# A change to a kernel

A Trainium2 kernel in raw Bass. Each change is traced through the code before it is run; then its result is given, and at the end why.

## The inputs

From the reference program:

~~~python
D_MODEL = 1024
BATCH = 1
SEQ = 512
DEPTH = 2
GRID_W = 64
NA_HEADS = 8
NA_HEAD_DIM = 64
NA_WIN_ROWS = 8
NA_WIN_COLS = 16
MLA_HEADS = 8
MLA_Q_RANK = 256
MLA_KV_RANK = 128
MLA_NOPE_DIM = 64
MLA_ROPE_DIM = 32
MLA_V_DIM = 64
ROPE_THETA = 10000.0
D_FF = 4 * D_MODEL
Q_BLOCK = 128
NORM_EPS = 1e-6
NA_WIDTH = NA_HEADS * NA_HEAD_DIM
MLA_WIDTH = MLA_HEADS * MLA_V_DIM
IN_SIZES = (NA_WIDTH, NA_WIDTH, NA_WIDTH, MLA_Q_RANK, MLA_KV_RANK, MLA_ROPE_DIM, 2 * D_MODEL)
IN_COLS = sum(IN_SIZES)
RPB_ROWS = 2 * NA_WIN_ROWS - 1
RPB_COLS = 2 * NA_WIN_COLS - 1
DEPTH_2 = 1
HEAD_DIM = 64
MIX_WIDTH = D_MODEL
GROUP_WIDTH = MIX_WIDTH // 4
CONV_WIDTH = 3
POOL_WINDOWS = (2, 4, 8, 16)
POOL_GROUP = GROUP_WIDTH // len(POOL_WINDOWS)
DSA_HEADS = GROUP_WIDTH // HEAD_DIM
IDX_HEADS = 8
IDX_DIM = 64
DSA_TOPK_MAX = 256
MOBA_HEADS = GROUP_WIDTH // HEAD_DIM
MOBA_BLOCK = 256
MOBA_TOPB_MAX = 3
REL_BUCKETS = 32
REL_MAX_DIST = 128
N_ATTN_HEADS = DSA_HEADS + MOBA_HEADS
def setup_inputs(seed=0):
    out = dict(first_inputs(seed))
    for name, value in second_inputs(seed + 1).items():
        if name != "x":
            out[name + "_2"] = value
    return out
def setup_inputs(seed=0):
    import zlib
    import numpy as np
    out = dict(_drawn_inputs(seed))
    spreads = {}
    factors = {'b_gate': 8.0,
     'rpb': 7.759,
     'g_q': 8.0,
     'g_kv': 3.471,
     'pool_scale_2': 3.005,
     'g_ple_2': 23.337}
    for name, (base, spread) in spreads.items():
        noise = np.random.default_rng([zlib.crc32(name.encode()), seed]).standard_normal(out[name].shape)
        drawn = base * np.exp(spread * noise) if base else spread * noise
        out[name] = __import__('jax').numpy.asarray(drawn.astype(out[name].dtype))
    for name, factor in factors.items():
        out[name] = (out[name] * factor).astype(out[name].dtype)
    return out
~~~

## The kernel

This version passes the check below. Parts that the changes do not touch are left out, as marked.

~~~python
from collections import Counter
from contextlib import ExitStack, contextmanager
import numpy as np
import concourse.bass as bass
from concourse import mybir
F32 = mybir.dt.float32
F32R = mybir.dt.float32r
I32 = mybir.dt.int32
ALU = mybir.AluOpType
ACT = mybir.ActivationFunctionType
AX = mybir.AxisListType
P = 128
D = 1024
S = 512
KT = D // P
TT = S // P
DEPTH = 2
CH = 2048
# ... lines 19 to 21 left out
ROWS, COLS = 8, 64
NAH = MLAH = 8
HD = 64
C_Q, C_K, C_V, C_CQ, C_CKV, C_UQ, C_UKV = 0, 2, 4, 6, 7, 8, 9
C_GNA, C_BNA, C_GMLA, C_BMLA, C_OUT, C_FF = 10, 14, 16, 20, 22, 26
FFJ = 4
C_LAYER = C_FF + 8 * FFJ
C2_IX, C2_Z, C2_V, C2_OUT, C2_GU, C2_DOWN, C2_PG, C2_PP, C2_END = 0, 3, 11, 13, 17, 39, 55, 59, 60
H2T = 22
N_CHUNK = DEPTH * C_LAYER + C2_END
ADA_PRO = 4
ADA_LAY = 4
V_GMIX, V_GMLP, V_BG, V_GQ, V_GKV, NV1 = 0, 8, 16, 32, 34, 35
W_GF, W_PRE, W_PS, W_CW, W_MPOST, W_FPRE, W_FPOST, W_PLE, NV2 = 0, 8, 16, 18, 24, 32, 40, 48, 56
M_SHA, M_SCA, M_GA, M_SHM, M_SCM, M_GM = (NV1 + 8 * i for i in range(6))
class View:
    def __init__(self, eng, made, per, entered):
        self.eng, self.made, self.per, self.entered = eng, made, per, entered
# ... lines 40 to 43 left out
        self.last = False
# ... lines 45 to 51 left out
    def next(self, name, k=1, unit=1):
        self.n[name] += k * unit
        return self.value(name, self.n[name])
    def count(self, name, k):
        return self.value(name, self.n[name] + k)
    def skip(self, name, k=1):
        self.n[name] += k
    def own(self, name):
        return self.value(name, self.p[name])
    def tick(self, name, unit=1):
        frame = 0 if self.l is None else 3 if self.last else 2 if self.j is not None else 1
        self.made[name][frame] += unit
        self.p[name] += unit
        return unit
    @contextmanager
    def layers(self):
        self.n, self.p = Counter(), Counter()
# ... lines 69 to 74 stand in the diff
    @contextmanager
    def ff(self):
        n0, p0 = Counter(self.n), Counter(self.p)
        self.eng.sem_inc(self.entered)
        with self.eng.Fori(0, FFJ) as j:
            self.j = j
            yield
        self.j = None
        self.n, self.p = n0, p0
        for name, (_, _, ff) in self.per.items():
# ... lines 85 to 91 stand in the diff
prod_ready p_in dve_chain fin_out sum_step ada2_used acc_ready vec2_ready half_used bias_step
""".split()
def build(nc, per, a, out):
    made = {n: [0, 0, 0, 0] for n in SIGNALS}
    with ExitStack() as ctx:
        def sem(name):
            return ctx.enter_context(nc.semaphore(name))
        x_in = sem("x_in")
        consts_in = sem("consts_in")
# ... lines 101 to 106 stand in the diff
        lin_out = sem("lin_out")
        sq_ready = sem("sq_ready")
        sq_used = sem("sq_used")
# ... lines 110 to 112 left out
        act_ready = sem("act_ready")
        x_ready = sem("x_ready")
# ... lines 115 to 144 left out
        sems = dict(osplit_ready=osplit_ready, act_ready=act_ready, o_copied=o_copied)
# ... lines 146 to 159 left out
        w_hi = sem("w_hi")
        w_split = sem("w_split")
        mlp_entered = sem("mlp_entered")
# ... lines 163 to 168 left out
        act_hi = fixed("act_hi", [KT, S], F32R)
        act_lo = fixed("act_lo", [KT, S], F32R)
        raw = fixed("raw", [2, CH])
        whi = fixed("whi", [2, CH], F32R)
        wlo = fixed("wlo", [2, CH], F32R)
        ident = fixed("ident", [P])
# ... lines 175 to 177 left out
        rstd = fixed("rstd", [S])
        ssum = fixed("ssum", [S])
        tmp = fixed("tmp", [2, S])
        cur = fixed("cur", [NV1 + 48])
        scl = fixed("scl", [2, KT])
        vec1 = fixed("vec1", [DEPTH, NV1])
        vec2 = fixed("vec2", [NV2])
# ... lines 185 to 192 left out
        iw = fixed("iw", [TT, 8])
        top8 = fixed("top8", [8])
        cosT = fixed("cosT", [S])
        sinT = fixed("sinT", [S])
# ... lines 197 to 199 left out
        def at(name, kb, shape, dt=F32):
            off = arena0 + int(kb * 1024)
            assert off + 4 * int(np.prod(shape)) <= arena_end, (name, kb, arena0, arena_end)
            return nc.alloc_sbuf_tensor_at(name, [P] + shape, dt, offset=off)
        ada = at("ada", 0, [KT, D])
        acc = at("acc", 62, [2, D])
        xin = at("xin", 32, [TT, D])
        cT = at("cT", 49, [KT])
        csig = at("csig", 49.5, [KT])
        posi = at("posi", 50, [S], I32)
# ... lines 210 to 215 stand in the diff
        KTn = at("KTn", 24, [4, S])
        Ve = at("Ve", 32, [TT, S])
        Vo = at("Vo", 40, [3, S])
# ... lines 219 to 229 left out
        craw = at("craw", 56, [3, S])
        cn_hi = at("cn_hi", 62, [3, S], F32R)
        cn_lo = at("cn_lo", 68, [3, S], F32R)
# ... lines 233 to 246 left out
        ik = at("ik", 40, [S])
        V2 = at("V2", 42, [TT, S])
        wide = at("wide", 50, [8, S])
        selm = at("selm", 66, [1152])
        ixr = at("ixr", 70.5, [2, S])
        p2_sb = at("p2_sb", 0, [4, S])
# ... lines 253 to 258 stand in the diff
        poolw = at("poolw", 86, [2, P])
        pcnt = at("pcnt", 74.5, [2, S])
# ... lines 261 to 271 left out
        ps = ctx.enter_context(nc.psum_tensor("ps", [P, 8, 512], F32))
        B_S, B_T, B_O, B_N = 2, 4, 6, 7
# ... lines 274 to 312 left out
        def _(sp):
            v = View(sp, made, per, mlp_entered)
            xv = a["x"].rearrange("o (r c) d -> (o c) r d", r=ROWS)
            for t in range(TT):
                sp.dma_start(xin[:, t, :], xv[16 * t:16 * t + 16]).then_inc(x_in, v.tick("x_in", 16))
            for dst, src in ((ident, "ident"), (ones, "ones"), (namask, "namask"), (vec1, "vec1"),
                             (vec2, "vec2"), (modf, "bada"), (cT, "cT"), (invf, "invf")):
                sp.dma_start(dst if dst is modf else dst[:], a[src]).then_inc(consts_in, v.tick("consts_in", 16))
            sp.dma_start(posi[:], a["positions"].broadcast_to((P, S))).then_inc(pos_in, v.tick("pos_in", 16))
            for k in range(KT):
                sp.dma_start(ada[:, k, :], a["w_ada"][k]).then_inc(ada_landed[k], 16)
            for k in range(2):
                sp.dma_start(raw[:, k, :], a["w_stream"][k]).then_inc(raw_landed[k], 16)
# ... lines 326 to 330 left out
            with sp.Fori(1, N_CHUNK // 2) as i:
                for k in range(2):
                    sp.wait_ge(w_split, 2 * i + (k - 1))
                    sp.dma_start(raw[:, k, :], a["w_stream"][bass.ds(2 * i + k, 1)]
# ... lines 335 to 345 stand in the diff
            sc = nc.scalar
            def split_hi(c):
# ... lines 348 to 357 left out
                sc.activation(whi[:, k, :], raw[:, k, :], ACT.Copy).then_inc(w_hi, 1)
            def evac(i, dst, func=ACT.Copy, rows=slice(0, P), cols=S, **kw):
                act.wait_ge(lin_full, v.next("lin_full"))
                sc.activation(dst, ps[rows, i % 2, 0:cols], func, **kw).then_inc(lin_out, v.tick("lin_out"))
                act.wait_ge(lin_out, v.own("lin_out"))
                v.skip("lin_out")
            def square(t, src):
                if t >= 2:
                    act.wait_ge(sum_step, v.next("sum_step"))
                sc.activation(sq[:, t % 2, :], src, ACT.Square).then_inc(sq_ready, v.tick("sq_ready"))
                if t == KT - 1:
                    act.wait_ge(sum_step, v.next("sum_step", 2))
            def norm(n_tiles, dim, src=None, hi=None, shift=None):
                for t in range(n_tiles if src else 0):
                    if t >= 2:
                        act.wait_ge(sq_used, v.next("sq_used"))
                    sc.activation(sq[:, t % 2, :], src(t), ACT.Square).then_inc(sq_ready, v.tick("sq_ready"))
                act.wait_ge(sq_used, v.next("sq_used", min(2, n_tiles) if src else 1))
                sc.activation(std[:], ps[:, B_N, :], ACT.Sqrt, bias=eps[:, 0:1],
                              scale=1.0 / dim).then_inc(std_ready, v.tick("std_ready"))
                act.wait_ge(std_ready, v.own("std_ready"))
                for t in range(n_tiles if hi else 0):
                    act.wait_ge(scaled_ready, v.next("scaled_ready"))
                    if shift is None:
                        ins = sc.activation(hi(t), tmp[:, t % 2, :], ACT.Copy)
                    else:
                        ins = sc.activation(hi(t), tmp[:, t % 2, :], ACT.Identity, bias=shift(t))
                    ins.then_inc(hi_ready, v.tick("hi_ready"))
# ... lines 386 to 389 left out
            def attend(units, p, pt, sb, n=0, ada0=None):
                for i in range(len(units) + 4):
                    if i < len(units):
# ... lines 393 to 395 left out
                        src = sb[:, i % 2, 0:w] if biased else ps[:, B_S + i % 2, 0:w]
                        sc.activation(p[:, i % 4, 0:w], src, ACT.Exp, bias=nmax[:, i % 4, :],
                                      scale=-1.0 if biased else 1.0,
                                      accum_out=rsum[:, i % 4, :]).then_inc(exp_done, v.tick("exp_done"))
                    u = i - 3
                    if 0 <= u < len(units):
                        w = units[u]["n"]
                        act.wait_ge(pt_full, v.count("pt_full", u + 1))
                        if u >= 2:
                            act.wait_ge(pv_done, v.count("pv_done", u - 1))
                        sc.activation(pt[:, u % 2, 0:w], ps[:, B_T + u % 2, 0:w],
                                      ACT.Copy).then_inc(pt_copied, v.tick("pt_copied"))
                    u = i - 4
                    if units is b2_units and u >= 0 and u % 8 == 7:
                        act.wait_ge(pv_done, v.count("pv_done", u + 1))
                        sc.activation(act_hi[:, (6, 7, 4, 5)[u // 8], :], ps[:, B_O, :],
                                      ACT.Copy).then_inc(o_hi, v.tick("o_hi"))
# ... lines 413 to 421 left out
                v.skip("max_ready", len(units))
                v.skip("pt_full", len(units))
                v.skip("pv_done", len(units))
                act.wait_ge(o_copied, v.next("o_copied", len(units) // 8))
# ... lines 426 to 440 stand in the diff
                     shift=lambda t: cur[:, M_SHA + t:M_SHA + t + 1])
                for h in range(2):
# ... lines 443 to 446 left out
                for c in range(C_Q, C_V):
                    for i in range(2):
                        evac(n, (QT if c < C_K else KTn)[:, 2 * (c % 2) + i, :],
                             scale=HD ** -0.5 if c < C_K else 1.0)
# ... lines 451 to 458 left out
                    act.dma_start(Vo[0:64, o, :], Ve[64:128, o, :]).then_inc(vodd_in, v.tick("vodd_in", 16))
                    act.dma_start(Vo[64:128, o, :], Ve[0:64, o + 1, :]).then_inc(vodd_in, v.tick("vodd_in", 16))
# ... lines 461 to 466 stand in the diff
                        evac(n, rraw[0:64, 2, :], rows=slice(0, 64))
# ... lines 468 to 474 stand in the diff
                    b = ps[:, n % 2, :]
                    sc.activation(qT[0:64, 2 * t, :], b[0:64, :], ACT.Copy, scale=96 ** -0.5)
                    sc.activation(qT[0:64, 2 * t + 1, :], b[64:128, :], ACT.Copy,
                                           scale=96 ** -0.5).then_inc(lin_out, v.tick("lin_out"))
# ... lines 479 to 486 left out
                for t in range(4):
                    act.wait_ge(lin_full, v.next("lin_full"))
                    b = ps[:, n % 2, :]
                    sc.activation(kT[0:64, 2 * t, :], b[0:64, :], ACT.Copy)
                    sc.activation(kT[0:64, 2 * t + 1, :], b[64:128, :], ACT.Copy).then_inc(lin_out, v.tick("lin_out"))
# ... lines 492 to 553 left out
            for dst, src in ((relT, "relT"), (onehot, "onehot"), (poolw, "poolw"), (pcnt, "pcnt"),
                             (caus, "caus")):
                d = dst[0:32] if dst is relT or dst is onehot else dst[:]
                act.dma_start(d, a[src]).then_inc(small2_in, v.tick("small2_in", 16))
            norm(KT, D)
            for t in range(KT):
                act.wait_ge(scaled_ready, v.next("scaled_ready"))
                sc.activation(x[:, t, :].rearrange("p (r c) -> p r c", r=ROWS),
                                       tmp[:, t % 2, :].rearrange("p (c r) -> p r c", r=ROWS),
                                       ACT.Copy).then_inc(permuted, v.tick("permuted"))
# ... lines 564 to 567 left out
            act.wait_ge(lin_full, v.next("lin_full"))
            sc.activation(relrow[0:8, P - 1:P - 1 + S], ps[0:8, 0, :], ACT.Copy).then_inc(lin_out, v.tick("lin_out"))
# ... lines 570 to 575 left out
            norm(KT, D, hi=lambda t: act_hi[:, t, :])
            n = 1
            for c in range(2):
                for i in range(2):
# ... lines 580 to 588 stand in the diff
                t = m // 8 + 1
                act.wait_ge(ix_full, v.next("ix_full"))
                if m >= 2:
# ... lines 592 to 594 left out
            for c in range(8):
                for i in range(2):
                    dst = zc[:, 2 * c + i, :] if c < 4 else zq[:, 2 * c - 8 + i, :]
# ... lines 598 to 603 stand in the diff
                n += 1
            for c in range(2):
                for t in range(TT):
                    evac(n, V2[:, t, 256 * c:256 * c + 256], cols=256)
# ... lines 608 to 611 left out
            for t in range(4):
                sc.activation(act_hi[:, t, :], zc[:, t if t < 2 else 4 + t, :],
                              ACT.Copy).then_inc(hi_ready, v.tick("hi_ready"))
            act.wait_ge(ix_used, v.next("ix_used", 2))
# ... lines 616 to 622 stand in the diff
                evac(n, mixr[:, t, :])
                n += 1
                if t % 2:
# ... lines 626 to 629 left out
            for c in range(H2T):
                act.wait_ge(lin_full, v.next("lin_full"))
                sc.activation(std[:], ps[:, n % 2, :], ACT.Sigmoid)
                sc.activation(sq[:, 0, :], ps[:, n % 2, :], ACT.Copy).then_inc(lin_out, v.tick("lin_out"))
# ... lines 634 to 639 left out
                sc.activation(h2_hi[:, c, :], tmp[:, c % 2, :], ACT.Copy).then_inc(hi_ready, v.tick("hi_ready"))
                act.wait_ge(hi_ready, v.own("hi_ready"))
            for t in range(KT):
                act.wait_ge(half_used, v.next("half_used"))
                split_hi(C2_DOWN + 2 * t + 2)
                act.wait_ge(lin_full, v.next("lin_full"))
# ... lines 646 to 678 left out
        def _(dve):
            v = View(dve, made, per, mlp_entered)
            ve = nc.vector
            def chain(ins):
                ins.then_inc(dve_chain, v.tick("dve_chain"))
                dve.wait_ge(dve_chain, v.own("dve_chain"))
# ... lines 685 to 687 left out
            def norm(n_tiles, src, scale, hi, lo, shift=None):
                dve.wait_ge(std_ready, v.next("std_ready"))
                chain(ve.reciprocal(rstd[:], std[:]))
                for t in range(n_tiles + 1):
                    if t < n_tiles:
                        ve.scalar_tensor_tensor(tmp[:, t % 2, :], src(t), scale(t), rstd[:],
                                                         ALU.mult, ALU.mult).then_inc(scaled_ready, v.tick("scaled_ready"))
                        dve.wait_ge(scaled_ready, v.own("scaled_ready"))
                    if t:
                        dve.wait_ge(hi_ready, v.next("hi_ready"))
                        h = hi(t - 1).bitcast(F32)
                        if shift is None:
                            ins = ve.tensor_tensor(lo(t - 1), tmp[:, (t - 1) % 2, :], h, ALU.subtract)
                        else:
                            ins = ve.scalar_tensor_tensor(lo(t - 1), tmp[:, (t - 1) % 2, :],
                                                          shift(t - 1), h, ALU.add, ALU.subtract)
                        ins.then_inc(act_ready, v.tick("act_ready"))
                        dve.wait_ge(act_ready, v.own("act_ready"))
            def add_square(t):
                dve.wait_ge(sq_ready, v.next("sq_ready"))
                if t == 0:
                    ins = ve.tensor_copy(ssum[:], sq[:, 0, :])
                else:
                    ins = ve.tensor_tensor(ssum[:], ssum[:], sq[:, t % 2, :], ALU.add)
                ins.then_inc(sum_step, v.tick("sum_step"))
                dve.wait_ge(sum_step, v.own("sum_step"))
# ... lines 714 to 729 stand in the diff
                sc = selm[:, s0:s0 + n]
                if m % 16 == 0:
                    chain(ve.tensor_tensor(sc[:, n - P:n], sc[:, n - P:n], caus[:], ALU.add))
                chain(ve.max(top8[:], sc))
# ... lines 734 to 746 left out
            def modulation(summed, h):
                k = h % KT
                dve.wait_ge(ada2_landed[h % 2], v.l * (8 * KT * ADA_LAY) + 16 * (h // 2 + 1))
                if k == 0:
                    if h % (2 * KT):
                        dve.wait_ge(lin_full, v.next("lin_full"))
# ... lines 753 to 760 left out
            def attend(units, p, sb, obuf, summed=None, h0=0):
                for i in range(len(units) + 4):
                    if i < len(units):
# ... lines 764 to 768 left out
                        src = ps[:, B_S + i % 2, 0:n]
                        if u["sel"] is not None:
                            chain(ve.tensor_tensor(sb[:, i % 2, 0:n], src, u["sel"], ALU.add))
                            src = sb[:, i % 2, 0:n]
# ... lines 773 to 783 left out
                    if 0 <= w < len(units):
                        n = units[w]["n"]
                        dve.wait_ge(exp_done, v.count("exp_done", w + 1))
                        chain(ve.reciprocal(rinv[:, w % 4, :], rsum[:, w % 4, :]))
                        ve.tensor_scalar(p[:, w % 4, 0:n], p[:, w % 4, 0:n], rinv[:, w % 4, :], None,
                                         ALU.mult).then_inc(p_ready, v.tick("p_ready"))
                    w = i - 4
                    if w >= 0 and w % 8 == 7:
                        dve.wait_ge(pv_done, v.count("pv_done", w + 1))
# ... lines 793 to 796 left out
                        else:
                            ve.tensor_copy(obuf[:, w // 8, :], ps[:, B_O, :]).then_inc(
# ... lines 799 to 802 left out
                v.skip("s_full", len(units))
                v.skip("exp_done", len(units))
                v.skip("pv_done", len(units))
            ve.memset(eps[:], EPS)
# ... lines 807 to 832 stand in the diff
                for m in range(2):
                    for k in range(KT):
# ... lines 835 to 846 left out
                ve.tensor_tensor(modf[:, bass.ds(16 * i, 16)], ps[:, B_N, 0:16],
                                 modf[:, bass.ds(16 * i, 16)], ALU.add).then_inc(ada_taken, 1)
            dve.wait_ge(ada_taken, ADA_PRO // 2)
            with v.layers():
# ... lines 851 to 855 left out
                ins.then_inc(vec_ready, v.tick("vec_ready"))
                dve.wait_ge(vec_ready, v.own("vec_ready"))
                dve.wait_ge(vec_ready, v.next("vec_ready"))
                norm(KT, lambda t: x[:, t, :], lambda t: scl[:, 0, t:t + 1],
                     lambda t: act_hi[:, t, :], lambda t: act_lo[:, t, :],
                     lambda t: cur[:, M_SHA + t:M_SHA + t + 1])
                dve.wait_ge(bias_in, v.next("bias_in", NAH, 16))
                v.skip("lin_out", 16)
# ... lines 864 to 880 stand in the diff
                    chain(ve.tensor_tensor(rmul[:, 1, :], rraw[:, 2 + w, :], sinT[:], ALU.mult))
                    for h in range(4):
# ... lines 883 to 897 left out
                ve.scalar_tensor_tensor(scl[:, 1, :], cur[:, M_SCM:M_SCM + 8], 1.0,
                                        cur[:, V_GMLP:V_GMLP + 8], ALU.add,
                                        ALU.mult).then_inc(vec2_ready, v.tick("vec2_ready"))
# ... lines 901 to 966 left out
            def convolution(t):
# ... lines 968 to 974 left out
                ve.tensor_tensor(zc[:, t, :], ct[:, 1, :], zc[:, 4 + t, :],
                                 ALU.mult).then_inc(ya_ready, v.tick("ya_ready"))
                dve.wait_ge(ya_ready, v.own("ya_ready"))
            def pooling(t):
                src, wins = zc[:, 6 + t, :], []
                for k in range(4 if t else 2):
# ... lines 981 to 983 left out
                    src = dst
                    wins.append(dst)
                for k, r in enumerate((slice(0, 64), slice(64, P))):
                    win = wins[2 * t + k]
                    chain(ve.tensor_tensor(win[r], win[r], pcnt[r, t, :], ALU.mult))
# ... lines 989 to 995 stand in the diff
                score = selm[:, s0:s0 + n]
                dve.wait_ge(ix_relu, v.next("ix_relu"))
                if h == 0:
                    ins = ve.tensor_scalar(score, ixr[:, m % 2, 0:n], iw[:, t, 0:1], None, ALU.mult)
                else:
                    ins = ve.scalar_tensor_tensor(score, ixr[:, m % 2, 0:n], iw[:, t, h:h + 1],
                                                  score, ALU.mult, ALU.add)
# ... lines 1003 to 1009 stand in the diff
                    pooling(m - 10)
                if m >= 8:
# ... lines 1012 to 1025 left out
            for c in range(H2T):
                dve.wait_ge(lin_out, v.next("lin_out", 2))
                chain(ve.tensor_tensor(tmp[:, c % 2, :], sq[:, 0, :], std[:], ALU.mult))
                ve.tensor_tensor(tmp[:, c % 2, :], tmp[:, c % 2, :], sq[:, 1, :], ALU.mult).then_inc(prod_ready, v.tick("prod_ready"))
# ... lines 1030 to 1043 left out
            for t in range(KT):
                dve.wait_ge(lin_out, v.next("lin_out"))
                chain(ve.tensor_tensor(pg[:, t, :], pg[:, t, :], ybuf[:, t % 2, :], ALU.mult))
                ve.tensor_tensor(x[:, t, :], x[:, t, :], pg[:, t, :], ALU.add).then_inc(x_ready, v.tick("x_ready"))
                dve.wait_ge(x_ready, v.own("x_ready"))
        @block.tensor
        def _(pe):
            v = View(pe, made, per, mlp_entered)
            te = nc.tensor
            def bank(n):
                if v.n["lin_out"] >= 1:
                    pe.wait_ge(lin_out, v.count("lin_out", -1))
                v.skip("lin_out")
                return ps[:, n % 2, :]
            def chunk(c):
                n = v.l * C_LAYER + (c + 1)
                if v.j is not None:
                    n = n + v.j * 8
                pe.wait_ge(w_split, n)
                return whi[:, c % 2, :], wlo[:, c % 2, :]
            def three(out, w, a, start, stop, swap=False):
                (wh, wl), (ah, al) = w, a
                if swap:
                    (wh, wl), (ah, al) = a, w
# ... lines 1068 to 1091 stand in the diff
                            pe.wait_ge(sems[wait], v.next(wait))
                        ins = part(b, i, k)
                    ins.then_inc(lin_full, v.tick("lin_full"))
                    if after:
                        after()
                return n + tiles
            def by_token(n, c, kts, cols, src, width, after=None):
                wh, wl = chunk(c)
                for t in range(TT):
# ... lines 1101 to 1107 left out
                    ins.then_inc(lin_full, v.tick("lin_full"))
# ... lines 1109 to 1111 left out
            def norm(n_tiles):
                for t in range(n_tiles):
                    pe.wait_ge(sq_ready, v.next("sq_ready"))
                    te.matmul(ps[:, B_N, :], ones[:], sq[:, t % 2, :], start=(t == 0),
                              stop=(t == n_tiles - 1)).then_inc(sq_used, v.tick("sq_used"))
# ... lines 1117 to 1164 left out
            for t in range(KT):
# ... lines 1166 to 1168 left out
                ins.then_inc(lin_full, v.tick("lin_full"))
# ... lines 1170 to 1179 left out
            with v.layers():
                norm_x(0)
                n = linear(0, C_Q, 2, KT, 256, h, wait="act_ready")
# ... lines 1183 to 1185 left out
                    n = by_token(n, c, KT, 256, h, 256)
                pe.wait_ge(lin_out, v.count("lin_out", 0))
                pe.wait_ge(vodd_in, v.next("vodd_in", 6, 16))
# ... lines 1189 to 1196 stand in the diff
                pe.wait_ge(act_ready, v.next("act_ready"))
                ckv = lambda k: (cn_hi[:, 2, :], cn_lo[:, 2, :])
                n = linear(n, C_UKV, 4, 1, 1024, ckv)
                n = by_token(n, C_UKV, 1, 1024, ckv, 512)
                pe.wait_ge(lin_out, v.count("lin_out", 0))
# ... lines 1202 to 1205 left out
                for br in range(2):
                    for c in range(4):
                        n = linear(n, (C_GNA, C_GMLA)[br] + c, 2, KT, 256, h)
                    for c in range(2):
                        n = linear(n, (C_BNA, C_BMLA)[br] + c, 4, 4, 512, os,
                                   wait="osplit_ready" if c == 0 else None)
                for c in range(4):
                    n = linear(n, C_OUT + c, 2, KT, 256, h, wait="act_ready" if c == 0 else None)
# ... lines 1214 to 1216 left out
                with v.ff():
                    n = linear(n, C_FF, 2, KT, 256, h, wait=normed)
                    for c in range(1, 4):
                        n = linear(n, C_FF + c, 2, KT, 256, h)
                    for c in range(4, 8):
                        n = linear(n, C_FF + c, 2, KT, 256, hid, wait="act_ready" if c == 4 else None)
            norm_x(0)
            pe.wait_ge(small2_in, v.next("small2_in", 5, 16))
            v.skip("lin_out")
            te.matmul(ps[0:8, 0, :], relT[0:32, :], onehot[0:32, 0:S], start=True, stop=True).then_inc(lin_full, v.tick("lin_full"))
            norm_x()
            n = 1
# ... lines 1229 to 1244 stand in the diff
                t, hh = m // 8 + 1, m % 8
                r = slice(64 * (hh % 2), 64 * (hh % 2) + 64)
                if m >= 2:
# ... lines 1248 to 1256 stand in the diff
                te.matmul(b, poolw[:, t, :], zc[:, 6 + t, :], start=True,
                          stop=True).then_inc(lin_full, v.tick("lin_full"))
                n += 1
            for c in range(2):
                n = by_token(n, C2_V + c, KT, 256, h, 256, after=index_product)
            pe.wait_ge(lin_out, v.count("lin_out", 0))
            pe.wait_ge(ix_relu, v.next("ix_relu", 2))
            attend(b2_units, p2_sb, pt2_sb)
            pe.wait_ge(act_ready, v.next("act_ready", 4))
# ... lines 1266 to 1269 left out
            for c in range(H2T):
                n = linear(n, C2_GU + c, 2, KT, 256, h, wait="act_ready" if c == 0 else None)
            for t in range(KT):
                b = bank(n)
                for half in range(2):
                    wh, wl = chunk(C2_DOWN + 2 * t + half)
                    for k in range(11):
                        kk_ = 11 * half + k
                        if t == 0:
                            pe.wait_ge(act_ready, v.next("act_ready"))
# ... lines 1280 to 1283 left out
                ins.then_inc(lin_full, v.tick("lin_full"))
# ... lines 1285 to 1288 left out
            for t in range(2):
                b = bank(n)
                for k in range(TT):
                    ins = te.transpose(b[:, P * k:P * k + P], pin[:, k, P * t:P * t + P], ident[:])
                ins.then_inc(lin_full, v.tick("lin_full"))
                n += 1
            for c in range(4):
# ... lines 1296 to 1302 stand in the diff
                    for f in range(4):
                        ins = te.transpose(b[:, P * f:P * f + P], x[:, 4 * k + f, P * t:P * t + P],
                                           ident[:])
                    ins.then_inc(lin_full, v.tick("lin_full"))
                    n += 1
    return made
def host_constants():
    p = np.arange(P)
    f32 = np.float32
    ident = np.eye(P, dtype=f32)
# ... lines 1313 to 1320 left out
    invf = np.empty((P, 2), f32)
# ... lines 1322 to 1334 left out
    return dict(ident=ident, ones=ones, namask=namask.reshape(P, 3, 256), invf=invf, onehot=onehot,
                pcnt=pcnt, caus=caus)
def chunks(w, cols):
    k, n = w.shape
    c = w.reshape(k // P, P, n // cols, cols).transpose(2, 1, 0, 3).reshape(n // cols, P, -1)
    return np.pad(c, ((0, 0), (0, 0), (0, CH - c.shape[2])))
def columns(v):
    return v.reshape(-1, P).T
def kernel(**inputs):
# ... lines 1344 to 1346 left out
    stream, vec1 = [], []
    for l in range(DEPTH):
# ... lines 1349 to 1364 left out
        for j in range(FFJ):
            stream += [chunks(i["w_ff1"][l][:, D * j:D * j + D], 256),
                       chunks(i["w_ff2"][l][D * j:D * j + D], 256)]
        vec1.append(np.concatenate([columns(i[k][l]) for k in ("g_mix", "g_mlp", "b_gate", "g_q", "g_kv")], 1))
    w = i["w_in_2"][0]
# ... lines 1370 to 1376 stand in the diff
    gu = i["w_gate_up_2"][0].reshape(D, 2, H2T, P).transpose(0, 2, 1, 3).reshape(D, -1)
    stream.append(chunks(gu, 256))
    down = chunks_down(i["w_down_2"][0])
    stream += [down, chunks(i["w_ple_gate_2"][0], 256), chunks(i["w_ple_proj_2"][0], 1024)]
    stream = np.concatenate(stream)
# ... lines 1382 to 1390 left out
    vec2 = np.concatenate([columns(v) for v in (
# ... lines 1392 to 1400 left out
    for final in (False, True):
        nc = bacc.Bacc("TRN2", target_bir_lowering=False, num_devices=1)
        aps = {k: nc.dram_tensor("in_" + k, v.shape, mybir.dt.from_np(v.dtype), kind="ExternalInput").ap()
               for k, v in arrays.items()}
        out = nc.dram_tensor("out", (1, S, D), F32, kind="ExternalOutput").ap()
        made = build(nc, counts, aps, out)
# ... lines 1407 to 1412 left out
~~~

## The check

Each version is built for the chip and then run in the instruction-level simulator with its race detector on. The run must end, and the outputs must be finite and agree with the reference within bounds. A version can fail by a data race, a semaphore race, a deadlock, NaN or inf, wrong values, a read of memory that it has not written, or a refusal by the build. The simulator fills memory that was never written with NaN and refuses most reads of bytes that still belong to an earlier tile. The race detector takes semaphore waits and drains, with what follows from them, as order. Queue order serves between TensorE's matmuls and transposes, except in the row-tile case below; on another engine it does not order a compute instruction's write after an earlier compute instruction's read, whatever the distance. It also counts as data races, when nothing orders them, two engines on one PSUM bank and 32-partition quadrant, reads included; two matmuls from different row tiles of one tiling mode into one bank and quadrant; and two Pool instructions in which different Q7 cores both read or both write the same 16 partitions, the cores being counted from each operand's start partition. A wait on an engine's compute instruction covers its earlier compute instructions. Most reads of SBUF or PSUM bytes last written under another tensor's name are refused, padding included.

## Change 1, to the kernel above

~~~diff
--- before.py
+++ after.py
@@ -69,6 +69,8 @@
         with self.eng.Fori(0, DEPTH) as l:
             self.l = l
             yield
+        self.enter_block2()
+    def enter_block2(self):
         self.n, self.p = Counter(), Counter()
         self.l = DEPTH
         self.last = True
@@ -85,7 +87,7 @@
             self.n[name] += FFJ * ff
             self.p[name] += FFJ * ff
 SIGNALS = """
-x_in consts_in pos_in c_sig ang_ready sin_done vec_ready lin_full lin_out sq_ready sq_used
+x_in consts_in pos_in c_sig ang_ready sin_done pool_step x_added add_ready vec_ready lin_full lin_out sq_ready sq_used
 std_ready scaled_ready hi_ready act_ready x_ready vodd_in bias_in s_full max_ready exp_done
 p_ready pt_full pt_copied pv_done o_copied permuted rope_done osplit_hi osplit_ready merged_ready
 square_ready small2_in rel_ready rel_out wide_in ix_full ix_relu ix_used ya_ready pool_d o_hi
@@ -101,6 +103,9 @@
         pos_in = sem("pos_in")
         c_sig = sem("c_sig")
         ang_ready = sem("ang_ready")
+        pool_step = sem("pool_step")
+        add_ready = sem("add_ready")
+        x_added = sem("x_added")
         sin_done = sem("sin_done")
         vec_ready = sem("vec_ready")
         lin_full = sem("lin_full")
@@ -210,6 +215,7 @@
         ang = at("ang", 52, [2, S])
         kk = at("kk", 56, [2, S])
         invf = at("invf", 60, [2])
+        prod = at("prod", 70, [2, S])
         o_na = at("o_na", 0, [4, S])
         o_mla = at("o_mla", 8, [4, S])
         QT = at("QT", 16, [4, S])
@@ -253,6 +259,7 @@
         pt2_sb = at("pt2_sb", 8, [2, S])
         s2_sb = at("s2_sb", 12, [2, S])
         relT = at("relT", 16, [8])
+        iwT = at("iwT", 42, [S])
         onehot = at("onehot", 17, [S])
         relrow = at("relrow", 20, [640])
         caus = at("caus", 85, [P])
@@ -335,11 +342,57 @@
                                  .rearrange("o p f -> (o p) f")).then_inc(raw_landed[k], 16)
         @block.gpsimd
         def _(pool):
-            with pool.Fori(0, N_CHUNK // 2) as i:
-                for k in range(2):
-                    pool.wait_ge(w_hi, 2 * i + (k + 1))
-                    nc.gpsimd.tensor_tensor(wlo[:, k, :], raw[:, k, :], whi[:, k, :].bitcast(F32),
-                                            ALU.subtract).then_inc(w_split, 1)
+            v = View(pool, made, per, mlp_entered)
+            gp = nc.gpsimd
+            def step(ins):
+                ins.then_inc(pool_step, v.tick("pool_step"))
+                pool.wait_ge(pool_step, v.own("pool_step"))
+            def split_lo(k, n):
+                pool.wait_ge(w_hi, n)
+                gp.tensor_tensor(wlo[:, k, :], raw[:, k, :], whi[:, k, :].bitcast(F32),
+                                 ALU.subtract).then_inc(w_split, 1)
+            def split_pairs(first, last):
+                with pool.Fori(first // 2, last // 2) as i:
+                    for k in range(2):
+                        split_lo(k, 2 * i + (k + 1))
+            def add_to_x():
+                for t in range(KT):
+                    pool.wait_ge(add_ready, v.next("add_ready"))
+                    gp.tensor_tensor(x[:, t, :], x[:, t, :], tmp[:, t % 2, :],
+                                     ALU.add).then_inc(x_added, v.tick("x_added"))
+            pool.wait_ge(pos_in, v.next("pos_in", 1, 16))
+            pool.wait_ge(consts_in, v.next("consts_in", 8, 16))
+            step(gp.tensor_copy(kk[:, 0, :].rearrange("p (c r) -> p c r", r=ROWS),
+                                posi[:].rearrange("p (r c) -> p c r", r=ROWS)))
+            step(gp.tensor_scalar(ang[:, 0, :], kk[:, 0, :], invf[:, 0:1], None, ALU.mult))
+            big = 12582912.0
+            step(gp.tensor_scalar(kk[:, 0, :], ang[:, 0, :], 0.5 / np.pi, 0.0, ALU.mult, ALU.add))
+            step(gp.tensor_scalar(kk[:, 1, :], ang[:, 0, :], 0.5 / np.pi, 0.25, ALU.mult, ALU.add))
+            step(gp.tensor_scalar(kk[:], kk[:], big, None, ALU.add))
+            step(gp.tensor_scalar(kk[:], kk[:], big, None, ALU.subtract))
+            c1 = 6.28125
+            c2 = float(np.float32(np.round((2 * np.pi - c1) * 2 ** 20) / 2 ** 20))
+            c3 = float(2 * np.pi - c1 - c2)
+            step(gp.tensor_copy(ang[:, 1, :], ang[:, 0, :]))
+            for c in (c1, c2, c3):
+                step(gp.tensor_scalar(prod[:], kk[:], c, None, ALU.mult))
+                step(gp.tensor_tensor(ang[:], ang[:], prod[:], ALU.subtract))
+            step(gp.tensor_scalar(ang[:, 1, :], ang[:, 1, :], float(np.pi / 2), None, ALU.add))
+            step(gp.tensor_scalar(ang[:], ang[:], -3.1415925, 3.1415925, ALU.max, ALU.min))
+            gp.tensor_scalar(ang[:, 0, :], ang[:, 0, :], invf[:, 1:2], None,
+                             ALU.mult).then_inc(ang_ready, v.tick("ang_ready"))
+            v.enter_block2()
+            first = DEPTH * C_LAYER
+            mixed, fed = first + C2_GU + 2, first + C2_PG + 2
+            split_pairs(0, mixed - 1)
+            split_lo(0, mixed)
+            add_to_x()
+            split_lo(1, mixed + 1)
+            split_pairs(mixed + 1, fed - 1)
+            split_lo(0, fed)
+            add_to_x()
+            for c in range(fed, N_CHUNK):
+                split_lo(c % 2, c + 1)
         @block.scalar
         def _(act):
             v = View(act, made, per, mlp_entered)
@@ -426,15 +479,15 @@
             act.wait_ge(consts_in, v.next("consts_in", 8, 16))
             sc.activation(csig[:], cT[:], ACT.Sigmoid).then_inc(c_sig, v.tick("c_sig"))
             act.wait_ge(c_sig, v.own("c_sig"))
-            act.wait_ge(ang_ready, v.next("ang_ready"))
-            sc.activation(sinT[:], ang[:, 0, :], ACT.Sin)
-            sc.activation(cosT[:], ang[:, 1, :], ACT.Sin).then_inc(sin_done, v.tick("sin_done"))
-            act.wait_ge(sin_done, v.own("sin_done"))
             for t in range(KT):
                 evac(t, x[:, t, :])
                 square(t, x[:, t, :])
             for c in range(2):
                 split_hi(c)
+            act.wait_ge(ang_ready, v.next("ang_ready"))
+            sc.activation(sinT[:], ang[:, 0, :], ACT.Sin)
+            sc.activation(cosT[:], ang[:, 1, :], ACT.Sin).then_inc(sin_done, v.tick("sin_done"))
+            act.wait_ge(sin_done, v.own("sin_done"))
             with v.layers():
                 act.wait_ge(vec_ready, v.next("vec_ready"))
                 norm(KT, D, hi=lambda t: act_hi[:, t, :],
@@ -461,6 +514,8 @@
                 attend(na_units, p_sb, pt_sb, s_sb, n, 0)
                 n += 2
                 for i in range(4):
+                    if i == 2:
+                        norm(2, 256, src=lambda t: craw[:, t, :], hi=lambda t: cn_hi[:, t, :])
                     if i < 3:
                         evac(n, craw[:, i, :])
                     else:
@@ -468,7 +523,6 @@
                     n += 1
                     if i % 2:
                         split_hi(C_CQ + i // 2 + 2)
-                norm(2, 256, src=lambda t: craw[:, t, :], hi=lambda t: cn_hi[:, t, :])
                 norm(1, 128, src=lambda t: craw[:, 2, :], hi=lambda t: cn_hi[:, 2, :])
                 for t in range(4):
                     act.wait_ge(lin_full, v.next("lin_full"))
@@ -580,9 +634,14 @@
                     evac(n, iq[:, 2 * c + i, :])
                     n += 1
                 split_hi(c + 2)
-            evac(n, ik[:])
-            n += 1
-            evac(n, iw[:].rearrange("p t h -> p (t h)"), cols=32, scale=8 ** -0.5 * 64 ** -0.5)
+            act.wait_ge(lin_full, v.next("lin_full"))
+            b = ps[:, n % 2, :]
+            sc.activation(ik[0:64, :], b[0:64, :], ACT.Copy)
+            sc.activation(ik[64:P, :], b[0:64, :], ACT.Copy)
+            sc.activation(iwT[0:8, :], b[64:72, :], ACT.Copy,
+                          scale=8 ** -0.5 * 64 ** -0.5).then_inc(lin_out, v.tick("lin_out"))
+            act.wait_ge(lin_out, v.own("lin_out"))
+            v.skip("lin_out")
             n += 1
             split_hi(C2_Z + 1)
             def index_relu(m):
@@ -598,6 +657,9 @@
                     evac(n, dst, scale=HD ** -0.5 if c in (4, 6) else 1.0)
                     n += 1
                     index_relu(2 * c + i)
+                if c == 0:
+                    evac(n, iw[:].rearrange("p t h -> p (t h)"), cols=32)
+                    n += 1
                 split_hi(C2_Z + c + 2)
             for t in range(2):
                 evac(n, zc[:, 6 + t, :], scale=vec2[:, W_PS + t:W_PS + t + 1])
@@ -616,7 +678,7 @@
             attend(b2_units, p2_sb, pt2_sb, s2_sb)
             def added():
                 for t in range(KT):
-                    act.wait_ge(x_ready, v.next("x_ready"))
+                    act.wait_ge(x_added, v.next("x_added"))
                     square(t, x[:, t, :])
                 norm(KT, D, hi=lambda t: act_hi[:, t, :])
             for t in range(KT):
@@ -714,16 +776,17 @@
             def norm_add(src, w0):
                 dve.wait_ge(std_ready, v.next("std_ready"))
                 chain(ve.reciprocal(rstd[:], std[:]))
-                for t in range(KT):
-                    chain(ve.scalar_tensor_tensor(tmp[:, t % 2, :], src[:, t, :],
-                                                  vec2[:, w0 + t:w0 + t + 1], rstd[:],
-                                                  ALU.mult, ALU.mult))
-                    ve.tensor_tensor(x[:, t, :], x[:, t, :], tmp[:, t % 2, :],
-                                     ALU.add).then_inc(x_ready, v.tick("x_ready"))
-                    dve.wait_ge(x_ready, v.own("x_ready"))
-                    if t:
-                        add_square(t - 1)
-                add_square(KT - 1)
+                for t in range(KT + 3):
+                    if t < KT:
+                        if t >= 2:
+                            dve.wait_ge(x_added, v.next("x_added"))
+                        ve.scalar_tensor_tensor(tmp[:, t % 2, :], src[:, t, :],
+                                                vec2[:, w0 + t:w0 + t + 1], rstd[:],
+                                                ALU.mult, ALU.mult).then_inc(add_ready, v.tick("add_ready"))
+                        dve.wait_ge(add_ready, v.own("add_ready"))
+                    if t >= 3:
+                        add_square(t - 3)
+                dve.wait_ge(x_added, v.next("x_added", 2))
             def topk_round(m):
                 t = m // 16 + 1
                 s0, n = (0, 256, 640)[t - 1], P * (t + 1)
@@ -807,26 +870,6 @@
             dve.wait_ge(c_sig, v.next("c_sig"))
             ve.tensor_tensor(cact[:], cT[:], csig[:], ALU.mult).then_inc(cact_ready, 1)
             dve.wait_ge(cact_ready, 1)
-            dve.wait_ge(pos_in, v.next("pos_in", 1, 16))
-            dve.wait_ge(consts_in, v.next("consts_in", 8, 16))
-            chain(ve.tensor_copy(kk[:, 0, :].rearrange("p (c r) -> p c r", r=ROWS),
-                                 posi[:].rearrange("p (r c) -> p c r", r=ROWS)))
-            chain(ve.tensor_scalar(ang[:, 0, :], kk[:, 0, :], invf[:, 0:1], None, ALU.mult))
-            big = 12582912.0
-            chain(ve.tensor_scalar(kk[:, 0, :], ang[:, 0, :], 0.5 / np.pi, 0.0, ALU.mult, ALU.add))
-            chain(ve.tensor_scalar(kk[:, 1, :], ang[:, 0, :], 0.5 / np.pi, 0.25, ALU.mult, ALU.add))
-            chain(ve.tensor_scalar(kk[:], kk[:], big, None, ALU.add))
-            chain(ve.tensor_scalar(kk[:], kk[:], big, None, ALU.subtract))
-            c1 = 6.28125
-            c2 = float(np.float32(np.round((2 * np.pi - c1) * 2 ** 20) / 2 ** 20))
-            c3 = float(2 * np.pi - c1 - c2)
-            chain(ve.tensor_copy(ang[:, 1, :], ang[:, 0, :]))
-            for c in (c1, c2, c3):
-                chain(ve.scalar_tensor_tensor(ang[:], kk[:], -c, ang[:], ALU.mult, ALU.add))
-            chain(ve.tensor_scalar(ang[:, 1, :], ang[:, 1, :], float(np.pi / 2), None, ALU.add))
-            chain(ve.tensor_scalar(ang[:], ang[:], -3.1415925, 3.1415925, ALU.max, ALU.min))
-            ve.tensor_scalar(ang[:, 0, :], ang[:, 0, :], invf[:, 1:2], None, ALU.mult).then_inc(ang_ready, v.tick("ang_ready"))
-            dve.wait_ge(ang_ready, v.own("ang_ready"))
             for t in range(KT):
                 add_square(t)
             with dve.Fori(0, ADA_PRO // 2) as i:
@@ -864,17 +907,19 @@
                 v.skip("lin_full", 16)
                 attend(na_units, p_sb, s_sb, o_na, acc_na, 0)
                 v.skip("lin_out", 2)
-                dve.wait_ge(lin_out, v.next("lin_out", 4))
+                dve.wait_ge(lin_out, v.next("lin_out", 2))
+                norm(2, lambda t: craw[:, t, :], lambda t: cur[:, V_GQ + t:V_GQ + t + 1],
+                     lambda t: cn_hi[:, t, :], lambda t: cn_lo[:, t, :])
+                dve.wait_ge(lin_out, v.next("lin_out", 2))
+                norm(1, lambda t: craw[:, 2 + t, :], lambda t: cur[:, V_GKV:V_GKV + 1],
+                     lambda t: cn_hi[:, 2 + t, :], lambda t: cn_lo[:, 2 + t, :])
+                v.skip("sq_ready", 3)
                 ve.tensor_tensor(rmul[0:32, 0, :], rraw[0:32, 2, :], cosT[0:32, :], ALU.mult)
                 chain(ve.tensor_tensor(rmul[0:32, 1, :], rraw[32:64, 2, :], sinT[32:64, :], ALU.mult))
                 for h in range(MLAH):
                     ins = ve.tensor_tensor(kT[64:96, h, :], rmul[0:32, 0, :], rmul[0:32, 1, :], ALU.add)
                 ins.then_inc(rope_done, v.tick("rope_done"))
                 dve.wait_ge(rope_done, v.own("rope_done"))
-                for t0, k, c in ((0, 2, V_GQ), (2, 1, V_GKV)):
-                    norm(k, lambda t: craw[:, t0 + t, :], lambda t: cur[:, c + t:c + t + 1],
-                         lambda t: cn_hi[:, t0 + t, :], lambda t: cn_lo[:, t0 + t, :])
-                v.skip("sq_ready", 3)
                 dve.wait_ge(lin_out, v.next("lin_out", 8))
                 for w in range(2):
                     ve.tensor_tensor(rmul[:, 0, :], rraw[:, w, :], cosT[:], ALU.mult)
@@ -989,7 +1034,7 @@
                     ins = ve.tensor_tensor(zc[r, 6 + t, :], win[r], zc[r, 6 + t, :], ALU.subtract)
                 ins.then_inc(pool_d, v.tick("pool_d"))
                 dve.wait_ge(pool_d, v.own("pool_d"))
-            dve.wait_ge(lin_out, v.next("lin_out", 6))
+            dve.wait_ge(lin_out, v.next("lin_out", 8))
             for m in range(24):
                 t, h = m // 8 + 1, m % 8
                 s0, n = (0, 256, 640)[t - 1], P * (t + 1)
@@ -1003,7 +1048,7 @@
                 ins.then_inc(ix_used, v.tick("ix_used"))
                 dve.wait_ge(ix_used, v.own("ix_used"))
                 if m == 7:
-                    dve.wait_ge(lin_out, v.next("lin_out", 8))
+                    dve.wait_ge(lin_out, v.next("lin_out", 6))
                 if m in (8, 9):
                     convolution(m - 8)
                 elif m in (10, 11):
@@ -1068,24 +1113,31 @@
                 te.matmul(out, wh, ah, start=start, stop=False)
                 te.matmul(out, wh, al, start=False, stop=False)
                 return te.matmul(out, wl, ah, start=False, stop=stop)
-            def linear(n, c, tiles, kts, cols, src, wait=None, after=None):
+            def linear(n, c, tiles, kts, cols, src, wait=None, after=None, between=None):
                 wh, wl = chunk(c)
                 def part(b, i, k):
                     o = k * cols + P * i
                     return three(b, (wh[:, o:o + P], wl[:, o:o + P]), src(k), k == 0, k == kts - 1)
                 if wait is not None and tiles == 2:
-                    b = [bank(n), bank(n + 1)]
-                    for k in range(kts):
-                        if isinstance(wait, list):
-                            pe.wait_ge(act_ready, wait[k])
-                        else:
-                            pe.wait_ge(sems[wait], v.next(wait))
+                    b, lag = [bank(n)], 2
+                    for k in range(kts + lag):
+                        if k == lag:
+                            b.append(bank(n + 1))
                         for i in range(2):
-                            ins = part(b[i], i, k)
-                            if k == kts - 1:
+                            kt = k - lag * i
+                            if not 0 <= kt < kts:
+                                continue
+                            if i == 0 and isinstance(wait, list):
+                                pe.wait_ge(act_ready, wait[kt])
+                            elif i == 0:
+                                pe.wait_ge(sems[wait], v.next(wait))
+                            ins = part(b[i], i, kt)
+                            if kt == kts - 1:
                                 ins.then_inc(lin_full, v.tick("lin_full"))
                     return n + tiles
                 for i in range(tiles):
+                    if i and between:
+                        between()
                     b = bank(n + i)
                     for k in range(kts):
                         if i == 0 and wait is not None:
@@ -1189,8 +1241,7 @@
                 attend(na_units, p_sb, pt_sb, n, acc_na)
                 n += 2
                 n = linear(n, C_CQ, 2, KT, 256, h)
-                n = linear(n, C_CKV, 2, KT, 256, h)
-                norm(2)
+                n = linear(n, C_CKV, 2, KT, 256, h, between=lambda: norm(2))
                 norm(1)
                 cn = lambda k: (cn_hi[:, k, :], cn_lo[:, k, :])
                 n = linear(n, C_UQ, 8, 2, 1024, cn, wait="act_ready")
@@ -1229,16 +1280,6 @@
             for c in range(2):
                 n = linear(n, C2_IX + c, 2, KT, 256, h, wait="act_ready" if c == 0 else None)
             n = linear(n, C2_IX + 2, 1, KT, 256, h)
-            wh, wl = chunk(C2_IX + 2)
-            b = bank(n)
-            for t in range(TT):
-                for k in range(KT):
-                    o = 256 * k + P
-                    ins = three(b[:, 8 * t:8 * t + 8], (wh[:, o:o + 8], wl[:, o:o + 8]),
-                                (act_hi[:, k, P * t:P * t + P], act_lo[:, k, P * t:P * t + P]),
-                                k == 0, k == KT - 1, swap=True)
-            ins.then_inc(lin_full, v.tick("lin_full"))
-            n += 1
             index = iter(range(24))
             def index_product():
                 m = next(index)
@@ -1248,9 +1289,16 @@
                     pe.wait_ge(ix_relu, v.next("ix_relu"))
                 te.matmul(ps[:, B_S + m % 2, 0:P * (t + 1)], iq[r, hh // 2, P * t:P * t + P],
                           ik[r, 0:P * (t + 1)], start=True, stop=True).then_inc(ix_full, v.tick("ix_full"))
-            pe.wait_ge(lin_out, v.count("lin_out", -1))
+            pe.wait_ge(lin_out, v.count("lin_out", 0))
             for c in range(8):
                 n = linear(n, C2_Z + c, 2, KT, 256, h, after=index_product)
+                if c == 0:
+                    b = bank(n)
+                    for t in range(TT):
+                        ins = te.transpose(b[:, 8 * t:8 * t + 8], iwT[0:8, P * t:P * t + P],
+                                           ident[0:8, 0:8])
+                    ins.then_inc(lin_full, v.tick("lin_full"))
+                    n += 1
             pe.wait_ge(pool_d, v.next("pool_d", 2))
             for t in range(2):
                 b = bank(n)
@@ -1296,7 +1344,7 @@
                 n = linear(n, C2_PG + c, 2, KT, 256, h, wait="act_ready" if c == 0 else None)
             n = linear(n, C2_PP, KT, 2, 1024, lambda k: (pT_hi[:, k, :], pT_lo[:, k, :]),
                        wait="act_ready")
-            pe.wait_ge(x_ready, v.next("x_ready", 3 * KT))
+            pe.wait_ge(x_ready, v.next("x_ready", KT))
             for t in range(TT):
                 for k in range(2):
                     b = bank(n)
@@ -1370,7 +1418,7 @@
     o = np.cumsum([0] + [256] * 7 + [512, 64, 8, 256, 256, 256])
     part = lambda k: w[:, o[k]:o[k + 1]]
     stream.append(chunks(part(7), 256))
-    stream.append(chunks(np.concatenate([part(8), part(8), part(9), np.zeros((D, 120), w.dtype)], 1), 256))
+    stream.append(chunks(np.concatenate([part(8), part(9), np.zeros((D, 184), w.dtype)], 1), 256))
     for k in (0, 1, 2, 3, 4, 5, 10, 11):
         stream.append(chunks(part(k), 256))
     stream += [chunks(part(6), 256), chunks(part(12), 256), chunks(i["w_out_2"][0], 256)]
~~~

### Trace

1. Hunks in order.
- `View`: `enter_block2` split out of `layers`. Three signals are added: `pool_step`, `x_added`, `add_ready`.
- Tensors: `prod` at 70 KB (4 KB) and `iwT` at 42 KB (2 KB).
- Pool: angle work, low splits re-segmented, `add_to_x` twice.
- ACT: Sin moved after the x tiles; `norm(2, ...)` moved to `i == 2`; `ik`/`iwT` copies; `iw` evacuated after z chunk 0; `added` waits on `x_added`.
- DVE: `norm_add` hands the add to Pool; angles removed; norms reordered around the rope; `lin_out` counts 6/8 become 8/6.
- PE: `linear` lag of 2; `between`; `iw` through transposes; `x_ready` count 3*KT becomes KT.
- Host: index chunk is 64 + 8 + 184 columns.

2. `prod` and the prologue arena. `ada` is 0..32 KB, `xin` 32..48, `ang` 52..56, `kk` 56..60, `acc` 62..70, `prod` 70..74. The printed tensors are disjoint. Later users include `cn_lo` at 68..74. Can one be written before Pool finishes? ACT executes `act.wait_ge(ang_ready, ...)` before the layers. DVE's layer norm waits on `std_ready`, which ACT raises later, so the Pool reads are ordered first. SP's arena loads are partly left out; nothing printed writes there.

3. Removed DVE waits. DVE dropped its `consts_in` and `pos_in` waits. Does it now read `cT`, `modf` or `vec1` unordered? It still waits on `c_sig`, which ACT increments after `consts_in` reaches 8*16, covering all eight loads. `posi` is read only by Pool, behind its own wait. Closed.

4. Pool angles. Each `step` waits on its own completion, and the last instruction raises `ang_ready`. Operands are all SBUF, fp32 apart from the int32 `posi` copy. `prod = kk*c; ang -= prod` replaces the fused form with the same two operations; `prod` is written whole before each read. Clamp and sign remain. PSUM is not touched, as the Trainium skill (GPSIMD Engine Reference) requires. Each core keeps its own 16 partitions. Values agree.

5. Does Pool's split order match ACT's? C_LAYER = 26 + 32 = 58, first = 116, N_CHUNK = 176. `mixed` = 135, `fed` = 173. `split_pairs(0, 134)` covers chunks 0..133 with waits up to 134; `split_lo(0, 135)` is chunk 134, even. Then the add; `split_lo(1, 136)` is chunk 135; `split_pairs(136, 172)` runs i = 68..85, chunks 136..171; `split_lo(0, 173)` is chunk 172; the add; then c = 173, 174, 175 in slots 1, 0, 1. Total 176, none skipped.

6. Could the add block a split that PE needs first, or the reverse? Chunk 134 is C2_OUT + 5, that is C2_GU + 1. The lookahead is two chunks, as the visible `split_hi(C2_Z + c + 2)` shows; after the last C2_OUT chunk (offset 16) it is offset 18, chunk 134. The exact line after `if t % 2` is left out. Chunk 135 is due only after GU chunk 0 is consumed, which follows `added`. Second time: `split_hi(C2_DOWN + 2 * t + 2)` at t = 7 gives offset 55, and its pair 56 is chunk 172. Chunk 173 is due after the first PG chunk. No cycle appears.

7. `norm_add`. t = 0 and 1 write `tmp[0]` and `tmp[1]` and raise `add_ready`. t = 2 first waits for x_added 1, so Pool has finished reading `tmp[0]`. t = 3 waits for 2, then `add_square(0)` waits for ACT's square 0, which needs only x_added 1. ACT square 2 waits on sum_step 1, given at that trip. A middle trip, t = 5, waits for 4 and adds square 2. t = 8, 9, 10 add squares 5, 6, 7. Waits total 6 + 2 = 8, against Pool's 8. The next `tmp` or x use by DVE is therefore behind all adds. ACT reads x[:, t] behind `x_added` t+1.

8. Is x free when Pool overwrites it? Earlier DVE reads precede `add_ready`; earlier ACT squares were joined through `sq_ready`. Closed. PE's final transposes need only the last DVE loop's KT `x_ready` increments; that loop follows DVE's `x_added` waits, so 2*KT are correctly gone from 3*KT.

9. `linear` with lag 2. k = 0, 1: tile 0 only. k = 2: `b.append(bank(n + 1))`, then tile 0 kt 2 and tile 1 kt 0. k = 7: tile 0 ends and increments. k = 8, 9: tile 1 kt 6 and 7, then its increment. Activation waits stay one per kt on tile 0, and tile 1 lags, so its inputs are covered. Two open groups sit in different banks, so the zero-region rule of the Trainium skill (PSUM — Partial Sum Buffer) is respected. `bank(n + 1)` asks for tile n-1's evacuation, which depends on nothing in tile n.

10. The moved norm. PE: CQ tiles a, a+1; CKV tile a+2; norm(2); tile a+3; norm(1). ACT: evacuates `craw` 0 and 1, squares both, waits `sq_used` twice, Sqrt, hi copies, then `craw` 2. PE's tile a+2 needs only a's evacuation, so ACT's wait on `sq_used` is met. DVE waits lin_out 2, norms, waits 2 more, norms: 4 as before. Is bank 7 rewritten under the first Sqrt? norm(1)'s matmul waits for a square issued after `std_ready` was awaited. `std` is rewritten only after `scaled_ready`, which follows DVE's reciprocal. `tmp[0]` is rewritten after `hi_ready`. act_ready totals 3: UQ takes two, UKV one.

11. Rope of kT now follows both norms; it reads `rraw[.., 2]`, covered by the second lin_out wait of 2, and `rope_done` is still raised.

12. Index chunk. Tile columns 0..63 are ik, 64..71 iw. ACT copies `b[0:64]` to both halves of `ik` and `b[64:72]` to `iwT[0:8]`; partition starts 0 and 64, shifts of the kind already made for `qT`. Only the third raises `lin_out`; ACT is FIFO and the wait covers earlier ones. `split_hi(C2_Z + 1)` overwrites the chunk after its sole `lin_full`.

13. Transposes. PE waits `count("lin_out", 0)`, so `ik` and `iwT` are written. n on PE: 1, 5, 6, z in 6 and 7, iw in 8. ACT: the same, evacuating iw right after z1. Each `[8,128]` to `[128,8]` transpose, with `ident[0:8, 0:8]`, lands in columns 8t..8t+7 of bank 0, all from row tile 0, nothing accumulating. The neighbouring `index_product` at rows 64..127 uses bank 3. Bank 0's z0 is evacuated by the `bank(n)` wait. Evacuation fills all 32 of `iw`.

14. DVE counts: iq 4 + ik 1 + z 2 + iw 1 = 8 before m = 0; then 6 gives 14 = 4 + 1 + 8 + 1, all eight zc tiles. ACT relu 0 and 1 need no `ix_used`, so it reaches iw; no deadlock. `iwT` shares 42..44 with `V2`; V2 is written after iw's `lin_full` and wholly before reading. Positions of `zc`, `zq`, `iq` are left out, but V2 reserves that range in the same phase.

15. Weighing. The riskiest access is Pool's x update against DVE's `tmp` rewrite, closed by `dve.wait_ge(x_added, v.next("x_added"))` at `t >= 2` and the closing wait of 2. Counts, banks and chunk order all balance. What remains is in left-out lines. The forecast is a pass.

Verdict before the run: it passes the check (chance of passing: 86 in 100).

### Result

The version passed the check.

## Why change 1 passed

A near version read memory that it had not written, or went out of bounds:

~~~text
RuntimeError: Attempt to read data for sbuf tensor pcnt_136 (id: 93) accessed memory that's potentially conflicting with
  - iwT_131 (line 208, 
~~~

From that version to this one:

~~~diff
--- before.py
+++ after.py
@@ -260,5 +260,5 @@
         s2_sb = at("s2_sb", 12, [2, S])
         relT = at("relT", 16, [8])
-        iwT = at("iwT", 76, [S])
+        iwT = at("iwT", 42, [S])
         onehot = at("onehot", 17, [S])
         relrow = at("relrow", 20, [640])
~~~

The change adds `iwT`, 2 KiB wide, to a crowded arena, and its placement is where the change could most easily have broken. The line that keeps it right is `iwT = at("iwT", 42, [S])`.

Offset 42 KiB lies just past `ik` (40 to 42) and inside `V2` (42 to 50), which is not live yet. ACT writes `iwT[0:8]` before its `lin_out`. PE waits on `count("lin_out", 0)`, transposes `iwT`, and only later in queue order runs `by_token` for `V2`. ACT evacuates `V2` after that `lin_full`, and the evacuations refill all 512 columns of each tile.

The near version used 76 to 78. `pcnt` is `at("pcnt", 74.5, [2, S])`, so it spans 74.5 to 78.5. It is loaded by DMA before the block's first `norm` and read much later by `pooling` at m = 10 and 11. The `iwT` copy falls between the two, over the last 128 columns of `pcnt` row 0 and the first 384 of row 1 on partitions 0 to 7. The message names exactly that pair: a read of `pcnt` against `iwT`. The rule, from the message and the check, is that most reads of bytes last written under another tensor's name are refused.

On a chip. No chip run of this version is shown, and a pass in the simulator leaves that open.

The trace in hindsight. The forecast was right. Step 14 decided the placement: "`iwT` shares 42..44 with `V2`; V2 is written after iw's `lin_full`". It never compared `iwT` with `pcnt`; the sums clear it, since 44 is below 74.5. False: step 10, "waits `sq_used` twice"; the code makes one wait that advances by `min(2, n_tiles)`, that is 2. The other counts recompute, among them 176 chunks, `mixed` 135, `fed` 173, and 8 then 14 for `lin_out`. Step 6 leaned on a left-out split line, and steps 2 and 14 on left-out arena tensors. The result settles those doubts for the simulator only. Step 15 ranked Pool's x update as riskiest, while the near run failed on placement.

To carry over. When a change adds a scratch tensor at a fixed arena offset, compare its byte range with every tensor loaded earlier and still to be read, constants loaded by DMA included. Share bytes only with a tensor whose last read is ordered before the scratch tensor's first write, or with one written after the scratch tensor's last read and refilled before its own first read.
